# A change to a kernel

A Trainium2 kernel in Tile for eight cores. Each change is traced through the code before it is run; then its result is given, and at the end why.

## The inputs

From the reference program:

~~~python
D_MODEL = 1024
BATCH = 1
SEQ = 1024
DEPTH = 1
CHUNK = 64
LEFT_CHUNKS = 8
BAND = (LEFT_CHUNKS + 1) * CHUNK
ATT_HEADS = 8
ATT_HEAD_DIM = 64
ATT_WIDTH = ATT_HEADS * ATT_HEAD_DIM
MAX_REL = 128
LRU_WIDTH = D_MODEL
LRU_BLOCKS = 16
LRU_BLOCK = LRU_WIDTH // LRU_BLOCKS
CONV_WIDTH = 4
LRU_C = 8.0
D_FF = 2816
N_SUB = 3
EPS = 1e-6
PROJ_SIZES = (ATT_WIDTH, ATT_WIDTH, ATT_WIDTH, LRU_WIDTH, LRU_WIDTH, D_MODEL, D_MODEL)
PROJ_WIDTH = sum(PROJ_SIZES)
kernel_name = "hybrid_chunked_attn_rglru_macaron_block"
_drawn_inputs = setup_float32
def setup_float32(seed: int = 0) -> dict:
    key = jax.random.key(0)
    ks = jax.random.split(key, 24)
    L, D, F, W = DEPTH, D_MODEL, D_FF, LRU_WIDTH
    nrm = lambda k, shape, fan_in: jax.random.normal(k, shape, jnp.float32) * (fan_in ** -0.5)
    u = jax.random.uniform(ks[20], (L, W), jnp.float32, 0.9, 0.999)
    p = u ** (1.0 / LRU_C)
    lam = jnp.log(p) - jnp.log1p(-p)
    return {
        "x": jax.random.normal(ks[0], (BATCH, SEQ, D), jnp.float32),
        "c": jax.random.normal(ks[1], (BATCH, D), jnp.float32),
        "w_ada": nrm(ks[2], (L, D, N_SUB * 3 * D), D) * 0.5,
        "b_ada": 0.02 * jax.random.normal(ks[3], (L, N_SUB * 3 * D), jnp.float32),
        "norm_pre": 1.0 + 0.05 * jax.random.normal(ks[4], (L, N_SUB, D), jnp.float32),
        "norm_post": 1.0 + 0.05 * jax.random.normal(ks[5], (L, N_SUB, D), jnp.float32),
        "ffn1_w_gu": nrm(ks[6], (L, D, 2 * F), D),
        "ffn1_w_down": nrm(ks[7], (L, F, D), F),
        "w_in": nrm(ks[8], (L, D, PROJ_WIDTH), D),
        "rel_bias": 0.5 * jax.random.normal(ks[9], (L, ATT_HEADS, 2 * MAX_REL + 1), jnp.float32),
        "conv_w": nrm(ks[10], (L, CONV_WIDTH, W), CONV_WIDTH),
        "conv_b": 0.02 * jax.random.normal(ks[11], (L, W), jnp.float32),
        "lru_wa": nrm(ks[12], (L, LRU_BLOCKS, LRU_BLOCK, LRU_BLOCK), LRU_BLOCK),
        "lru_ba": 0.02 * jax.random.normal(ks[13], (L, W), jnp.float32),
        "lru_wx": nrm(ks[14], (L, LRU_BLOCKS, LRU_BLOCK, LRU_BLOCK), LRU_BLOCK),
        "lru_bx": 0.02 * jax.random.normal(ks[15], (L, W), jnp.float32),
        "lru_lambda": lam,
        "w_att_o": nrm(ks[16], (L, ATT_WIDTH, D), ATT_WIDTH),
        "w_rec_o": nrm(ks[17], (L, W, D), W),
        "w_out": nrm(ks[18], (L, D, D), D),
        "ffn2_w_gu": nrm(ks[19], (L, D, 2 * F), D),
        "ffn2_w_down": nrm(ks[21], (L, F, D), F),
    }
def setup_float32(seed=0):
    import zlib
    import numpy as np
    out = dict(_drawn_inputs(seed))
    spreads = {}
    factors = {'norm_post': 3.156, 'rel_bias': 3.193, 'conv_b': 3.043, 'lru_ba': 26.935, 'lru_bx': 8.0}
    for name, (base, spread) in spreads.items():
        noise = np.random.default_rng([zlib.crc32(name.encode()), seed]).standard_normal(out[name].shape)
        drawn = base * np.exp(spread * noise) if base else spread * noise
        out[name] = __import__('jax').numpy.asarray(drawn.astype(out[name].dtype))
    for name, factor in factors.items():
        out[name] = (out[name] * factor).astype(out[name].dtype)
    return out
def setup_inputs():
    return {k: jnp.asarray(v).astype(jnp.bfloat16) for k, v in setup_float32(0).items()}
~~~

## The kernel

This version passes the check below.

~~~python
import concourse.bass as bass
from concourse import mybir
from concourse.kernels.custom_comms.operand import DstId, get_peer_info, remote_transfer
from concourse.libnrt import PhysicalAddress, logical_to_physical_core_id
BF = mybir.dt.bfloat16
F32 = mybir.dt.float32
ACTF = mybir.ActivationFunctionType
ALU = mybir.AluOpType
AX = mybir.AxisListType
EIGHT = ("core_a", "core_b", "hbm")
D = 1024
DFF = 2816
FL = DFF // 8
EPS = 1e-6
NEG = -1.0e30
def input_shard_spec():
    return {
        "x": (None, EIGHT, None),
        "c": (None, EIGHT),
        "w_ada": (None, EIGHT, None),
        "rel_bias": (None, EIGHT, None),
        "conv_w": (None, None, EIGHT),
        "conv_b": (None, EIGHT),
        "lru_wa": (None, EIGHT, None, None),
        "lru_ba": (None, EIGHT),
        "lru_wx": (None, EIGHT, None, None),
        "lru_bx": (None, EIGHT),
        "lru_lambda": (None, EIGHT),
    }
def kernel(tc, ins, outs):
    nc = tc.nc
    out = outs[0]
    GROUP = [list(range(8))]
    pid = nc.sync.partition_id()
    from contextlib import ExitStack
    with ExitStack() as es:
        P = lambda name, bufs=1, **k: es.enter_context(tc.sbuf_pool(name=name, bufs=bufs, **k))
        dst = P("dst")
        cst = P("cst")
        wts = P("wts")
        reg = P("reg")
        work = P("work", 2)
        psum = es.enter_context(tc.psum_pool(name="mm", bufs=4))
        psum2 = es.enter_context(tc.psum_pool(name="mm2", bufs=2))
        es.enter_context(tc.manual_schedule(engines={mybir.EngineType.PE}))
        hta = dst.tile([128, 8, 8, 128], BF, name="hta")
        htb = dst.tile([128, 8, 8, 128], BF, name="htb")
        ract = dst.tile([128, 22, 128], BF, name="ract")
        rrec = dst.tile([128, 8, 128], BF, name="rrec")
        rg = dst.tile([128, 8, 256], BF, name="rg")
        ratt = dst.tile([128, 4, 128], BF, name="ratt")
        rmod0 = dst.tile([128, 8, 16], F32, name="rmod0")
        rmod1 = dst.tile([128, 8, 56], F32, name="rmod1")
        def after(dma, *insts):
            for i in insts:
                tc.add_manual_dep(dma.ins, i.ins.name, mybir.DependencyInfo(mybir.DependencyClass.Sync, mybir.DependencyReason.DATA),
                                  reason="load behind the exchange")
        def behind(inst, prev):
            tc.add_manual_dep(inst.ins, prev.ins.name, mybir.DependencyInfo(mybir.DependencyClass.NoSync, mybir.DependencyReason.DATA),
                              reason="issue order")
            return inst
        xb0 = cst.tile([128, 1024], BF, name="xb0")
        nc.sync.dma_start(out=xb0[:], in_=ins["x"][0])
        ccol = cst.tile([128, 1], BF, name="ccol")
        nc.sync.dma_start(out=ccol[:], in_=ins["c"][0].rearrange("(p o) -> p o", o=1))
        rb = cst.tile([1, 257], BF, name="rb")
        rflip = cst.tile([128, 2], BF, name="rflip")
        ada = wts.tile([128, 9216], BF, name="ada", tag="A")
        nc.sync.dma_start(out=ada[:, 0:2048], in_=ins["w_ada"][0][:, 0:2048])
        def load_gu(name):
            g = wts.tile([128, 8, FL], BF, name=name + "g", tag="wg")
            u = wts.tile([128, 8, FL], BF, name=name + "u", tag="wu")
            src = ins[name][0]
            d = nc.sync.dma_start(out=g[:], in_=src[:, bass.ds(pid * FL, FL)].rearrange("(k p) f -> p k f", p=128))
            second = lambda: nc.sync.dma_start(out=u[:], in_=src[:, bass.ds(pid * FL + DFF, FL)].rearrange("(k p) f -> p k f", p=128))
            return g, u, d, second
        wg1, wu1, _, load_u1 = load_gu("ffn1_w_gu")
        vrow = cst.tile([128, 128], BF, name="vrow")
        nc.sync.dma_start(out=vrow[0:72, :], in_=ins["b_ada"][0].rearrange("(j p) -> j p", p=128))
        nc.sync.dma_start(out=vrow[72:96, :], in_=ins["norm_pre"][0].rearrange("s (j p) -> (s j) p", p=128))
        nc.sync.dma_start(out=vrow[96:120, :], in_=ins["norm_post"][0].rearrange("s (j p) -> (s j) p", p=128))
        def load_down(name, *behind):
            t = reg.tile([128, 22, 1024], BF, name=name, offset=0)
            src = ins[name][0].rearrange("(R t q) d -> t R q d", t=22, q=16)
            for a in range(22):
                after(nc.sync.dma_start(out=t[:, a, :], in_=src[a]), *behind)
            return t
        vrow2 = cst.tile([8, 128], BF, name="vrow2")
        wina = wts.tile([128, 8, 384], BF, name="wina")
        winb = wts.tile([128, 8, 320], BF, name="winb")
        win = ins["w_in"][0]
        def load_win(dst_ap, base, n):
            d = nc.sync.dma_start(out=dst_ap, in_=win[:, bass.ds(pid * n + base, n)].rearrange("(k p) f -> p k f", p=128))
            after(d, lastac)
        def load_mixer():
            load_win(wina[:, :, 128:256], 1536, 128)
            load_win(wina[:, :, 0:64], 0, 64)
            load_win(wina[:, :, 64:128], 512, 64)
            load_win(wina[:, :, 256:384], 2560, 128)
            load_win(winb[:, :, 0:64], 1024, 64)
            load_win(winb[:, :, 64:192], 3584, 128)
            load_win(winb[:, :, 192:320], 4608, 128)
        ident = cst.tile([128, 128], BF, name="ident")
        anti = cst.tile([128, 128], BF, name="anti")
        halfi = cst.tile([128, 128], BF, name="halfi")
        ones = cst.tile([128, 128], BF, name="ones")
        nhalf = cst.tile([128, 1], F32, name="nhalf")
        warm = cst.tile([128, 1], F32, name="warm")
        nc.vector.memset(nhalf[:], -0.5)
        nc.scalar.activation(out=warm[:], in_=nhalf[:], func=ACTF.Silu)
        nc.vector.memset(ident[:], 0.0)
        nc.vector.memset(ones[:], 1.0)
        nc.vector.memset(anti[:], 0.0)
        nc.vector.memset(halfi[:], 0.0)
        for t, v, pat, base in ((ident, 1.0, -1, 0), (anti, 1.0, 1, -127), (halfi, 0.5, -1, 0)):
            nc.gpsimd.affine_select(out=t[:], in_=t[:], compare_op=ALU.not_equal, fill=v, base=base,
                                    pattern=[[pat, 128]], channel_multiplier=1)
        bh = cst.tile([128, 640], BF, name="bh")
        wab = cst.tile([128, 128], BF, name="wab")
        wxb = cst.tile([128, 128], BF, name="wxb")
        def load_small():
            nc.sync.dma_start(out=rflip[:], in_=ins["rel_bias"][0, 0, 0:256].rearrange("(a p) -> p a", p=128))
            nc.sync.dma_start(out=rb[:], in_=ins["rel_bias"][0])
            nc.sync.dma_start(out=vrow2[0:4, :], in_=ins["conv_w"][0])
            for i, n in enumerate(["conv_b", "lru_ba", "lru_bx", "lru_lambda"]):
                nc.sync.dma_start(out=vrow2[4 + i:5 + i, :], in_=ins[n][:, :])
            nc.gpsimd.memset(wab[:], 0.0)
            nc.gpsimd.memset(wxb[:], 0.0)
            for b in range(2):
                s = slice(64 * b, 64 * b + 64)
                nc.sync.dma_start(out=wab[s, s], in_=ins["lru_wa"][0, b])
                nc.sync.dma_start(out=wxb[s, s], in_=ins["lru_wx"][0, b])
        def position_bias():
            rrow = cst.tile([1, 768], BF, name="rrow")
            rr = nc.vector.tensor_copy(out=rrow[:, 0:512], in_=rb[:, 256:257].to_broadcast([1, 512]))
            behind(rr, last0[2])
            pfl = psum.tile([1, 256], F32, name="pfl", tag="mm")
            nc.tensor.matmul(pfl[:, 0:128], lhsT=rflip[:, 1:2], rhs=anti[:], start=True, stop=True)
            nc.tensor.matmul(pfl[:, 128:256], lhsT=rflip[:, 0:1], rhs=anti[:], start=True, stop=True)
            nc.vector.tensor_copy(out=rrow[:, 512:768], in_=pfl[:])
            rdram = nc.dram_tensor("rdram", [768], BF)
            nc.sync.dma_start(out=rdram[:].rearrange("(o n) -> o n", o=1), in_=rrow[:])
            hankel = bass.AP(tensor=rdram, offset=0, ap=[[1, 128], [1, 640]])
            nc.sync.dma_start(out=bh[:], in_=hankel)
        es.enter_context(tc.collective(
            replica_groups=GROUP,
            shared_outs=[hta[:], htb[:], ract[:], rrec[:], rg[:], ratt[:], rmod0[:], rmod1[:]],
            sems=28,
        ))
        cc = tc._current_collective
        semi = iter(cc.sems)
        def send(dst_ap, src_ap, acq, **kw):
            s = next(semi)
            inc = cc.remote_dma_broadcast_einops(dst_ap, src_ap, remote_sem=s, **kw)
            cc.wait_inc(s, inc, acquire=[acq])
        def rsqrt(ms):
            r = work.tile([128, 1], F32, name="rstd")
            nc.gpsimd.tensor_tensor(out=r[:], in0=ms, in1=nhalf[:], op=ALU.pow)
            return r
        PIECES = ((0, 1), (1, 3), (3, 6), (6, 8))
        def keep_warm(n):
            pw = psum2.tile([128, 512], F32, name="pw", tag="ps")
            for i in range(n):
                nc.tensor.matmul(pw[:], lhsT=ident[:], rhs=xb0[:, 0:512], start=True, stop=True)
        def transposes(srcs, scl, shf, hsrc, ht):
            last = []
            for n, (k0, k1) in enumerate(PIECES):
                pt = psum.tile([128, k1 - k0, 128], F32, name="ptn", tag="mm")
                for kk in range(k0, k1):
                    for i, (xs, dg) in enumerate(srcs):
                        nc.tensor.matmul(pt[:, kk - k0, :], lhsT=xs[:, kk * 128:(kk + 1) * 128], rhs=dg[:], start=(i == 0), stop=(i == len(srcs) - 1))
                if scl is None:
                    eng = nc.scalar.copy if n % 2 else nc.vector.tensor_copy
                    last.append(eng(out=hsrc[:, k0:k1, :], in_=pt[:]))
                else:
                    for kk in range(k0, k1):
                        o = hsrc[:, kk, :]
                        sc, sf = scl[:, kk:kk + 1], shf[:, kk:kk + 1]
                        if n % 2:
                            last.append(nc.scalar.activation(out=o, in_=pt[:, kk - k0, :], func=ACTF.Identity, scale=sc, bias=sf))
                        else:
                            last.append(nc.vector.tensor_scalar(out=o, in0=pt[:, kk - k0, :], scalar1=sc, scalar2=sf, op0=ALU.mult, op1=ALU.add))
                dv = ht[:, :, k0:k1, :]
                send(dv.rearrange("p r k t -> p r (k t)"), hsrc[:, k0:k1, :].rearrange("p k t -> p (k t)"), dv,
                     repeat="R p f -> S p R f")
            return last
        cact = cst.tile([128, 1], BF, name="cact")
        nc.scalar.activation(out=cact[:], in_=ccol[:], func=ACTF.Silu)
        hs0 = work.tile([128, 8, 128], BF, name="hs", tag="hs", bufs=1)
        junk = work.tile([128, 1024], BF, name="junk", tag="junk", bufs=1)
        ss0 = cst.tile([128, 1], F32, name="ss0")
        ss1 = cst.tile([128, 1], F32, name="ss1")
        nc.scalar.activation(out=junk[:, 0:512], in_=xb0[:, 0:512], func=ACTF.Square, accum_out=ss0[:])
        nc.vector.scalar_tensor_tensor(out=junk[:, 512:1024], in0=xb0[:, 512:1024], scalar=1.0, in1=xb0[:, 512:1024],
                                       op0=ALU.mult, op1=ALU.mult, accum_out=ss1[:])
        nc.vector.tensor_scalar_add(out=ss1[:], in0=ss1[:], scalar1=D * EPS)
        sxx = cst.tile([128, 1], F32, name="sxx0")
        nc.vector.tensor_scalar(out=sxx[:], in0=ss0[:], scalar1=ss1[:], scalar2=1.0 / D, op0=ALU.add, op1=ALU.mult)
        r0 = rsqrt(sxx[:])
        dg0 = work.tile([128, 128], BF, name="dgn")
        nc.vector.tensor_scalar_mul(out=dg0[:], in0=ident[:], scalar1=r0[:])
        def ada_piece(j0, j1, rm):
            n = j1 - j0
            pm = psum.tile([128, n], F32, name="pm", tag="mm")
            for j in range(n):
                nc.tensor.matmul(pm[:, j:j + 1], lhsT=ada[:, (j0 + j) * 128:(j0 + j + 1) * 128], rhs=cact[:], start=True, stop=True)
            sm = cst.tile([128, n], F32, name=f"sm{j0}")
            cp = nc.vector.tensor_copy(out=sm[:], in_=pm[:])
            send(rm[:], sm[:], rm[:], repeat="R p f -> S p R f")
            return cp
        smc = ada_piece(0, 16, rmod0)
        last0 = transposes([(xb0, dg0)], None, None, hs0, hta)
        after(load_u1(), *last0)
        mod = cst.tile([128, 72], F32, name="mod")
        scl0 = cst.tile([128, 8], F32, name="scl0")
        arrived = []
        def bulk1():
            d = nc.sync.dma_start(out=ada[:, 2048:9216], in_=ins["w_ada"][0][:, 2048:9216])
            after(d, *arrived)
            load_small()
            return load_down("ffn1_w_down", *arrived)
        wreco = wts.tile([128, 8, 1024], BF, name="wreco")
        watto = wts.tile([128, 4, 1024], BF, name="watto")
        pvec = psum.tile([128, 128], F32, name="pvec", tag="mm")
        nc.tensor.matmul(pvec[:, 0:120], lhsT=vrow[0:120, :], rhs=ident[0:120, 0:120], start=True, stop=True)
        vec = cst.tile([128, 128], F32, name="vec")
        nc.vector.tensor_copy(out=vec[:, 0:120], in_=pvec[:, 0:120])
        def mod_finish(j0, j1, rm):
            nc.vector.tensor_reduce(out=mod[:, j0:j1], in_=rm[:].rearrange("p r j -> p j r"), axis=AX.X, op=ALU.add)
            nc.vector.tensor_add(out=mod[:, j0:j1], in0=mod[:, j0:j1], in1=vec[:, j0:j1])
        scl = [scl0] + [cst.tile([128, 8], F32, name=f"scl{s}") for s in (1, 2)]
        gcol = [cst.tile([128, 8], F32, name=f"gcol{s}") for s in range(3)]
        grow = [cst.tile([128, 1024], BF, name=f"grow{s}") for s in range(3)]
        shf = [mod[:, 24 * s:24 * s + 8] for s in range(3)]
        def mk_scl(s):
            nc.vector.scalar_tensor_tensor(out=scl[s][:], in0=mod[:, 24 * s + 8:24 * s + 16], scalar=1.0,
                                           in1=vec[:, 72 + 8 * s:80 + 8 * s], op0=ALU.add, op1=ALU.mult)
        def mk_gate(s):
            nc.vector.scalar_tensor_tensor(out=gcol[s][:], in0=mod[:, 24 * s + 16:24 * s + 24], scalar=(0.5, 1.0, 0.5)[s],
                                           in1=vec[:, 96 + 8 * s:104 + 8 * s], op0=ALU.mult, op1=ALU.mult)
            dgg = work.tile([128, 8, 128], BF, name="dgg", tag="junk", bufs=1)
            nc.vector.tensor_tensor(out=dgg[:], in0=ident[:].unsqueeze(1).to_broadcast([128, 8, 128]),
                                    in1=gcol[s][:].unsqueeze(2).to_broadcast([128, 8, 128]), op=ALU.mult)
            pb = psum2.tile([128, 1024], F32, name="pb", tag="ps")
            for h in range(2):
                nc.tensor.matmul(pb[:, h * 512:(h + 1) * 512], lhsT=ones[:], rhs=dgg[:, 4 * h:4 * h + 4, :], start=True, stop=True)
            nc.scalar.copy(out=grow[s][:], in_=pb[:])
        mod_finish(0, 16, rmod0)
        mk_scl(0)
        for k in range(8):
                v = hta[:, :, k, :]
                i = nc.vector.tensor_scalar(out=v, in0=v, scalar1=scl[0][:, k:k + 1], scalar2=shf[0][:, k:k + 1], op0=ALU.mult, op1=ALU.add)
                if k == 0:
                    arrived.append(i)
        wd1 = bulk1()
        dcw = cst.tile([128, 4, 128], BF, name="dcw")
        hba = cst.tile([128, 2], F32, name="hba")
        sp = cst.tile([128, 1], F32, name="sp")
        ch = cst.tile([128, 1], F32, name="ch")
        nch = cst.tile([128, 1], F32, name="nch")
        def lru_vectors():
            pvec = psum.tile([128, 128], F32, name="pvec", tag="mm")
            nc.tensor.matmul(pvec[:, 0:8], lhsT=vrow2[:], rhs=ident[0:8, 0:8], start=True, stop=True)
            nc.vector.tensor_copy(out=vec[:, 120:128], in_=pvec[:, 0:8])
            for j in range(4):
                nc.vector.tensor_scalar_mul(out=dcw[:, j, :], in0=ident[:], scalar1=vec[:, 120 + j:121 + j])
            nc.vector.tensor_scalar_mul(out=hba[:], in0=vec[:, 125:127], scalar1=0.5)
            nc.scalar.activation(out=sp[:], in_=vec[:, 127:128], func=ACTF.Softplus, scale=-1.0)
            nc.vector.tensor_scalar_mul(out=ch[:], in0=sp[:], scalar1=-4.0)
            nc.vector.tensor_scalar_mul(out=nch[:], in0=sp[:], scalar1=2.0)
        TS = ((0, 8), (8, 16), (16, 22))
        def ffn_up(ht, wg, wu, hook=None, g_first=False):
            tiles = []
            def g_mm(i, ks):
                t0, t1 = TS[i]
                m = (t1 - t0) * 16
                if len(tiles) <= i:
                    tiles.append((m, [psum.tile([128, 512], F32, name="pg", tag="mm") for _ in range(2)]))
                for k in ks:
                    for h in range(2):
                        nc.tensor.matmul(tiles[i][1][h][0:m, :], lhsT=wg[:, k, t0 * 16:t1 * 16], rhs=ht[:, 4 * h:4 * h + 4, k, :], start=(k == 0), stop=(k == 7))
            def u_mm(i, ks, pu):
                t0, t1 = TS[i]
                m = (t1 - t0) * 16
                for k in ks:
                    for h in range(2):
                        nc.tensor.matmul(pu[0:m, h, :], lhsT=wu[:, k, t0 * 16:t1 * 16], rhs=ht[:, 4 * h:4 * h + 4, k, :], start=(k == 0), stop=(k == 7))
            if g_first:
                g_mm(0, range(8))
                g_mm(1, range(8))
            for i, (t0, t1) in enumerate(TS):
                if i == 2 and hook is not None:
                    hook()
                cs = slice(t0 * 16, t1 * 16)
                pu = psum2.tile([128, 2, 512], F32, name="pu", tag="ps")
                for k in range(8):
                    if not (g_first and i < 2):
                        g_mm(i, (k,))
                    u_mm(i, (k,), pu)
                m, pg = tiles[i]
                ac = work.tile([128, 1024], BF, name="ac")
                for h in range(2):
                    sg = work.tile([128, 512], BF, name="sg")
                    nc.scalar.activation(out=sg[0:m, :], in_=pg[h][0:m, :], func=ACTF.Silu)
                    la = nc.vector.tensor_tensor(out=ac[0:m, h * 512:(h + 1) * 512], in0=pu[0:m, h, :], in1=sg[0:m, :], op=ALU.mult)
                dv = ract[:, t0:t1, :]
                send(dv, ac[0:m].rearrange("p (s f) -> p s f", s=8), dv, rearrange="R (t q) S f -> S (R q) t f", sizes=dict(q=16))
            return la
        COLSF = (slice(0, 512), slice(512, 896), slice(896, 1024))
        COLSM = (slice(0, 512), slice(512, 768), slice(768, 1024))
        def out_tiles(cols):
            return [psum.tile([128, c.stop - c.start], F32, name="py", tag="mm") for c in cols]
        def ffn_down(wd, hook=None):
            py = out_tiles(COLSF)
            for i, (t0, t1, h) in enumerate(((0, 8, 0), (8, 16, 0), (0, 16, 1), (16, 22, 0), (16, 22, 1), (0, 22, 2))):
                for t in range(t0, t1):
                    nc.tensor.matmul(py[h][:], lhsT=ract[:, t, :], rhs=wd[:, t, COLSF[h]], start=(t == 0), stop=(t == 21))
                if hook is not None:
                    hook(i)
            return py
        def norm_chain(py, hcs, s, x_f, x_b, sxx, xname, final=False):
            ssy = work.tile([128, 3], F32, name="ssy", bufs=1)
            syy = work.tile([128, 3], F32, name="syy", bufs=1)
            sxy = work.tile([128, 3], F32, name="sxy", bufs=1)
            yg = work.tile([128, 1024], BF, name="yg", bufs=1)
            sy0 = work.tile([128, 1], F32, name="sy0", bufs=1)
            def sq_y(h):
                junk = work.tile([128, 512], BF, name="junka", tag="junka")
                nc.scalar.activation(out=junk[:, 0:py[h].shape[1]], in_=py[h][:], func=ACTF.Square, scale=1.0 / 32, accum_out=ssy[:, h:h + 1])
            def gated(h):
                return nc.vector.tensor_tensor(out=yg[:, hcs[h]], in0=py[h][:], in1=grow[s][:, hcs[h]], op=ALU.mult)
            def cross(h):
                junk = work.tile([128, 512], BF, name="junkv", tag="junkv")
                nc.vector.scalar_tensor_tensor(out=junk[:, 0:py[h].shape[1]], in0=yg[:, hcs[h]], scalar=2.0 / D, in1=x_b[:, hcs[h]],
                                               op0=ALU.mult, op1=ALU.mult, accum_out=sxy[:, h:h + 1])
            def sq_yg(h):
                junk = work.tile([128, 512], BF, name="junka", tag="junka")
                nc.scalar.activation(out=junk[:, 0:py[h].shape[1]], in_=yg[:, hcs[h]], func=ACTF.Square, scale=1.0 / 32, accum_out=syy[:, h:h + 1])
            sq_y(0)
            gated(0)
            nc.vector.tensor_scalar_add(out=sy0[:], in0=ssy[:, 0:1], scalar1=EPS)
            if not final:
                sq_yg(0)
                cross(0)
            sq_y(1)
            gated(1)
            nc.vector.tensor_add(out=sy0[:], in0=sy0[:], in1=ssy[:, 1:2])
            if not final:
                cross(1)
                nc.vector.tensor_add(out=sxy[:, 0:1], in0=sxy[:, 0:1], in1=sxy[:, 1:2])
            sq_y(2)
            ms = work.tile([128, 1], F32, name="ms")
            nc.vector.tensor_add(out=ms[:], in0=ssy[:, 2:3], in1=sy0[:])
            r = rsqrt(ms[:])
            gated(2)
            if not final:
                sq_yg(1)
                nc.vector.tensor_add(out=syy[:, 0:1], in0=syy[:, 0:1], in1=syy[:, 1:2])
                sq_yg(2)
                cross(2)
            if final:
                x3 = work.tile([128, 1024], BF, name=xname, tag="junk", bufs=1)
                for h in range(4):
                    hc = slice(h * 256, (h + 1) * 256)
                    nc.vector.scalar_tensor_tensor(out=x3[:, hc], in0=yg[:, hc], scalar=r[:], in1=x_f[:, hc], op0=ALU.mult, op1=ALU.add)
                return x3
            s2 = work.tile([128, 2], F32, name="s2", bufs=1)
            nc.vector.tensor_add(out=s2[:, 1:2], in0=sxy[:, 0:1], in1=sxy[:, 2:3])
            nc.vector.tensor_scalar(out=s2[:, 0:1], in0=syy[:, 0:1], scalar1=syy[:, 2:3], scalar2=r[:], op0=ALU.add, op1=ALU.mult)
            t1 = work.tile([128, 1], F32, name="t1", bufs=1)
            nc.vector.tensor_scalar(out=t1[:], in0=s2[:, 0:1], scalar1=s2[:, 1:2], scalar2=r[:], op0=ALU.add, op1=ALU.mult)
            sxn = cst.tile([128, 1], F32, name="sx" + xname)
            nc.vector.tensor_add(out=sxn[:], in0=t1[:], in1=sxx[:])
            r2 = rsqrt(sxn[:])
            dga = work.tile([128, 128], BF, name="dgna")
            dgb = work.tile([128, 128], BF, name="dgnb")
            nc.vector.tensor_scalar(out=dga[:], in0=ident[:], scalar1=r[:], scalar2=r2[:], op0=ALU.mult, op1=ALU.mult)
            nc.vector.tensor_scalar_mul(out=dgb[:], in0=ident[:], scalar1=r2[:])
            return yg, r, [(yg, dga), (x_b, dgb)], sxn
        def mod_rest():
            ada_piece(16, 72, rmod1)
            lru_vectors()
            position_bias()
        def gates(i):
            if i in (1, 2):
                mk_gate(i - 1)
        lastac = ffn_up(hta, wg1, wu1, mod_rest, g_first=True)
        load_mixer()
        after(nc.sync.dma_start(out=watto[:], in_=ins["w_att_o"][0].rearrange("(p t) d -> p t d", t=4)), lastac)
        mod_finish(16, 72, rmod1)
        mk_scl(1)
        mk_scl(2)
        py1 = ffn_down(wd1, gates)
        wout = wts.tile([128, 8, 1024], BF, name="wout", tag="A")
        yg1, rr1, srcs, sxx1 = norm_chain(py1, COLSF, 0, xb0, xb0, sxx, "x1")
        keep_warm(9)
        hs1 = work.tile([128, 8, 128], BF, name="hs", tag="hs", bufs=1)
        last1 = transposes(srcs, scl[1], shf[1], hs1, htb)
        x1 = cst.tile([128, 1024], F32, name="x1")
        after(nc.scalar.activation(out=warm[:], in_=nhalf[:], func=ACTF.Gelu_apprx_tanh), *last1)
        i = nc.vector.scalar_tensor_tensor(out=x1[:], in0=yg1[:], scalar=rr1[:], in1=xb0[:], op0=ALU.mult, op1=ALU.add)
        after(i, *last1)
        x1b = work.tile([128, 1024], BF, name="xbf", bufs=1)
        nc.vector.tensor_copy(out=x1b[:], in_=x1[:])
        wg2, wu2, d, load_u2 = load_gu("ffn2_w_gu")
        d = (d, load_u2())
        d = (nc.sync.dma_start(out=wreco[:], in_=ins["w_rec_o"][0].rearrange("(k p) d -> p k d", p=128)),) + d + (
            nc.sync.dma_start(out=wout[:], in_=ins["w_out"][0].rearrange("(k p) d -> p k d", p=128)),)
        for i in d:
            after(i, *last1)
        for r, c in ((slice(64, 128), slice(576, 640)), (slice(0, 64), slice(0, 64))):
            after(nc.vector.memset(bh[r, c], NEG), *last1)
        off = [0]
        def rt(shape, dt, name, nbuf=1):
            sz = 1
            for v in shape[1:]:
                sz *= v
            sz *= 4 if dt == F32 else 2
            sz = -(-sz // 32) * 32
            t = [reg.tile(shape, dt, name=f"{name}{i}", offset=off[0] + i * sz) for i in range(nbuf)]
            off[0] += sz * nbuf
            assert off[0] <= 22 * 2048, off[0]
            return t[0] if nbuf == 1 else t
        xrp = rt([128, 1028], BF, "xrp")
        xc = rt([128, 1024], BF, "xc")
        tr = rt([128, 1024], F32, "tr")
        aa = rt([128, 1024], F32, "aa")
        ti = rt([128, 1024], BF, "ti")
        sq = rt([128, 1024], BF, "sq")
        bb = rt([128, 1024], BF, "bb")
        gy = rt([128, 1024], BF, "gy")
        rec = rt([128, 1024], BF, "rec")
        qk = rt([128, 1024], BF, "qk")
        kp = rt([128, 1024], BF, "kp")
        vv = rt([128, 8, 128], BF, "vv")
        gs = rt([128, 8, 256], BF, "gs")
        ats = rt([64, 8, 128], BF, "ats")
        pe = rt([128, 640], BF, "pe", 3)
        pT = rt([128, 5, 128], BF, "pT", 2)
        after(nc.vector.memset(xrp[:, 0:4], 0.0), *last1)
        after(nc.vector.memset(kp[64:128, :], 0.0), *last1)
        after(nc.vector.memset(vv[:, :, 64:128], 0.0), *last1)
        keep_warm(4)
        pxr = [psum.tile([128, 512], F32, name="pxr", tag="mm") for _ in range(2)]
        pqk = [psum.tile([128, 512], F32, name="pqk", tag="mm") for _ in range(2)]
        pyr = psum2.tile([128, 2, 512], F32, name="pyr", tag="ps")
        for k in range(8):
            for lo, pp in ((128, (pxr[0][:], pxr[1][:])), (0, (pqk[0][:], pqk[1][:])), (256, (pyr[:, 0, :], pyr[:, 1, :]))):
                for h in range(2):
                    nc.tensor.matmul(pp[h], lhsT=wina[:, k, lo:lo + 128], rhs=htb[:, 4 * h:4 * h + 4, k, :], start=(k == 0), stop=(k == 7))
        nc.vector.tensor_copy(out=xrp[:, 4:516], in_=pxr[0][:])
        nc.scalar.copy(out=xrp[:, 516:1028], in_=pxr[1][:])
        for h in range(2):
            hs = slice(h * 512, (h + 1) * 512)
            nc.scalar.activation(out=qk[:, hs], in_=pqk[h][:], func=ACTF.Copy, scale=0.125)
            nc.vector.tensor_copy(out=kp[0:64, hs], in_=pqk[h][64:128, :])
        nc.scalar.activation(out=gy[:], in_=pyr[:].rearrange("p h f -> p (h f)"), func=ACTF.Gelu_apprx_tanh)
        def vproj(R):
            pv = psum.tile([128, 320], F32, name="pv", tag="mm")
            for k in range(8):
                nc.tensor.matmul(pv[:], lhsT=htb[:, R, k, :], rhs=winb[:, k, :], start=(k == 0), stop=(k == 7))
            nc.vector.tensor_copy(out=vv[:, R, 0:64], in_=pv[:, 0:64].rearrange("p (q t) -> p t q", t=4))
            return nc.scalar.activation(out=gs[:, R, :], in_=pv[:, 64:320], func=ACTF.Tanh, scale=0.5)
        span = lambda R: (max(0, R - 4), R + 1 - max(0, R - 4))
        def scores(R):
            b0, nb = span(R)
            nk = nb * 128
            j0 = (b0 - (R - 4)) * 128
            ps = psum2.tile([128, 640], F32, name="ps", tag="ps")
            for a, b in ((0, min(nk, 512)), (512, nk)):
                if b <= a:
                    continue
                nc.tensor.matmul(ps[:, a:b], lhsT=qk[:, R * 128:(R + 1) * 128], rhs=kp[:, b0 * 128 + a:b0 * 128 + b], start=True, stop=False)
                nc.tensor.matmul(ps[:, a:b], lhsT=anti[:], rhs=bh[:, j0 + a:j0 + b], start=False, stop=True)
            nm = work.tile([128, 1], F32, name="nm")
            nc.vector.reduce_max(out=nm[:], in_=ps[:, 0:nk], axis=AX.X, negate=True)
            su = work.tile([128, 1], F32, name="su")
            ex = nc.scalar.activation(out=pe[R % 3][:, 0:nk], in_=ps[:, 0:nk], func=ACTF.Exp, bias=nm[:], accum_out=su[:])
            ri = work.tile([128, 1], F32, name="ri")
            nc.vector.reciprocal(out=ri[:], in_=su[:])
            dg = work.tile([128, 128], BF, name="dga", bufs=3)
            nc.vector.tensor_scalar_mul(out=dg[:], in0=ident[:], scalar1=ri[:])
            return dg, su, ex
        def ptrans(R, dg):
            b0, nb = span(R)
            for a, b in ((0, min(nb, 4)), (4, nb)):
                if b <= a:
                    continue
                ptp = psum.tile([128, 4, 128], F32, name="ptp", tag="mm")
                for kb in range(a, b):
                    nc.tensor.matmul(ptp[:, kb - a, :], lhsT=pe[R % 3][:, kb * 128:(kb + 1) * 128], rhs=dg[:], start=True, stop=True)
                if a == 0:
                    tail = nc.scalar.copy(out=pT[R % 2][:, a:b, :], in_=ptp[:, 0:b - a, :])
                else:
                    nc.vector.tensor_copy(out=pT[R % 2][:, a:b, :], in_=ptp[:, 0:b - a, :])
            return tail
        def pvmul(R):
            b0, nb = span(R)
            po = psum.tile([128, 128], F32, name="po", tag="mm")
            for kb in range(nb):
                nc.tensor.matmul(po[:], lhsT=vv[:, b0 + kb, :], rhs=pT[R % 2][:, kb, :], start=(kb == 0), stop=(kb == nb - 1))
            nc.vector.tensor_copy(out=ats[:, R, :], in_=po[0:64, :])
        vproj(0)
        for h in range(2):
            pc = psum.tile([128, 512], F32, name="pc", tag="mm")
            for j in range(4):
                nc.tensor.matmul(pc[:], lhsT=dcw[:, j, :], rhs=xrp[:, h * 512 + 1 + j:h * 512 + 513 + j], start=(j == 0), stop=(j == 3))
            nc.vector.tensor_scalar_add(out=xc[:, h * 512:(h + 1) * 512], in0=pc[:], scalar1=vec[:, 124:125])
        dgs = {}
        def gate_mm(h):
            hs = slice(h * 512, (h + 1) * 512)
            for w, o, b in ((wab, tr, 0), (wxb, ti, 1)):
                pr = psum.tile([128, 512], F32, name="pr", tag="mm")
                nc.tensor.matmul(pr[:], lhsT=w[:], rhs=xc[:, hs], start=True, stop=True)
                nc.scalar.activation(out=o[:, hs], in_=pr[:], func=ACTF.Tanh, scale=0.5, bias=hba[:, b:b + 1])
        dgs[0], _, ex0 = scores(0)
        gate_mm(0)
        t1 = vproj(1)
        gate_mm(1)
        dgs[1], _, ex1 = scores(1)
        for h in range(2):
            hs = slice(h * 512, (h + 1) * 512)
            nc.scalar.activation(out=bb[:, hs], in_=tr[:, hs], func=ACTF.Tanh, scale=nch[:], bias=nch[:])
        root = behind(nc.scalar.activation(out=sq[:], in_=bb[:], func=ACTF.Sqrt, scale=0.25), t1)
        pre = behind(nc.scalar.activation(out=warm[:], in_=nhalf[:], func=ACTF.Exp), root)
        behind(ex0, pre)
        behind(ex1, pre)
        for R in (2, 3, 4, 5):
            behind(vproj(R), ex1)
        for h in range(2):
            hs = slice(h * 512, (h + 1) * 512)
            behind(nc.scalar.activation(out=aa[:, hs], in_=tr[:, hs], func=ACTF.Exp, scale=ch[:], bias=ch[:]), ex1)
            nc.vector.scalar_tensor_tensor(out=xc[:, hs], in0=ti[:, hs], scalar=1.0, in1=xc[:, hs], op0=ALU.add, op1=ALU.mult)
            nc.gpsimd.tensor_tensor(out=xc[:, hs], in0=xc[:, hs], in1=sq[:, hs], op=ALU.mult)
        for R in range(8):
            if R + 2 < 8:
                dgs[R + 2], su7, _ = scores(R + 2)
            tail = ptrans(R, dgs[R])
            if R < 2:
                hs = slice(R * 512, (R + 1) * 512)
                nc.vector.scalar_tensor_tensor(out=bb[:, hs], in0=aa[:, hs], scalar=1.0, in1=xc[:, hs], op0=ALU.add, op1=ALU.mult)
                nc.vector.tensor_tensor_scan(out=tr[:, hs], data0=aa[:, hs], data1=bb[:, hs], initial=tr[:, 511:512] if R else 0.0, op0=ALU.mult, op1=ALU.add)
                nc.gpsimd.tensor_tensor(out=rec[:, hs], in0=tr[:, hs], in1=gy[:, hs], op=ALU.mult)
            if R == 2:
                send(rrec[:], rec[:].rearrange("p (s f) -> p s f", s=8), rrec[:], rearrange="R p S f -> S p R f")
            if R + 6 < 8:
                vproj(R + 6)
            if R == 3:
                send(rg[:], gs[:], rg[:], rearrange="R p S f -> S p R f")
            if R >= 1:
                pvmul(R - 1)
        pvmul(7)
        send(ratt[:], ats[:], ratt[:], rearrange="R (t q) S f -> S (R q) t f", sizes=dict(q=16))
        behind(nc.scalar.activation(out=warm[:], in_=nhalf[:], func=ACTF.Silu), tail)
        prec = psum2.tile([128, 2, 512], F32, name="prec", tag="ps")
        m12 = [work.tile([128, 1024], BF, name=f"m{i}", bufs=1) for i in range(2)]
        for h in range(2):
            for k in range(8):
                nc.tensor.matmul(prec[:, h, :], lhsT=rrec[:, k, :], rhs=wreco[:, k, h * 512:(h + 1) * 512], start=(k == 0), stop=(k == 7))
        g4 = lambda ap: ap.rearrange("p (r f) -> p r f", r=4)
        for h in range(2):
            nc.vector.scalar_tensor_tensor(out=g4(m12[0][:, h * 512:(h + 1) * 512]), in0=rg[:, 4 * h:4 * h + 4, 128:256], scalar=1.0,
                                           in1=g4(prec[:, h, :]), op0=ALU.add, op1=ALU.mult)
        mgT = work.tile([128, 8, 128], BF, name="mgT", bufs=1)
        for h in range(2):
            pa = psum.tile([128, 512], F32, name="pa", tag="mm")
            for t in range(4):
                nc.tensor.matmul(pa[:], lhsT=ratt[:, t, :], rhs=watto[:, t, h * 512:(h + 1) * 512], start=(t == 0), stop=(t == 3))
            nc.vector.scalar_tensor_tensor(out=g4(m12[1][:, h * 512:(h + 1) * 512]), in0=rg[:, 4 * h:4 * h + 4, 0:128], scalar=1.0,
                                           in1=g4(pa[:]), op0=ALU.add, op1=ALU.mult)
        for h in range(2):
            pt = psum.tile([128, 4, 128], F32, name="ptm", tag="mm")
            for k in range(4):
                kk = 4 * h + k
                for i in range(2):
                    nc.tensor.matmul(pt[:, k, :], lhsT=m12[i][:, kk * 128:(kk + 1) * 128], rhs=halfi[:], start=(i == 0), stop=(i == 1))
            nc.vector.tensor_copy(out=mgT[:, 4 * h:4 * h + 2, :], in_=pt[:, 0:2, :])
            nc.scalar.copy(out=mgT[:, 4 * h + 2:4 * h + 4, :], in_=pt[:, 2:4, :])
        py2 = out_tiles(COLSM)
        for h in range(3):
            for k in range(8):
                nc.tensor.matmul(py2[h][:], lhsT=mgT[:, k, :], rhs=wout[:, k, COLSM[h]], start=(k == 0), stop=(k == 7))
        yg2, rr2, srcs, sxx2 = norm_chain(py2, COLSM, 1, x1, x1b, sxx1, "x2")
        keep_warm(9)
        hs2 = work.tile([128, 8, 128], BF, name="hs", tag="hs", bufs=1)
        last2 = transposes(srcs, scl[2], shf[2], hs2, hta)
        x2 = cst.tile([128, 1024], F32, name="x2")
        after(nc.vector.scalar_tensor_tensor(out=x2[:], in0=yg2[:], scalar=rr2[:], in1=x1[:], op0=ALU.mult, op1=ALU.add), *last2)
        wd2 = load_down("ffn2_w_down", *last2)
        keep_warm(4)
        ffn_up(hta, wg2, wu2)
        py3 = ffn_down(wd2, lambda i: mk_gate(2) if i == 1 else None)
        x3 = norm_chain(py3, COLSF, 2, x2, None, None, "x3", final=True)
        nc.sync.dma_start(out=out[0, 0:128, :], in_=x3[:])
        ov = out[0].rearrange("(r p) d -> p r d", p=128)
        o3 = [htb[:, 2 * h:2 * h + 2].rearrange("p r k t -> p (r k t)").rearrange("p (r f) -> p r f", r=8) for h in range(4)]
        osem = [next(semi) for _ in range(4)]
        for arm in tc.SwitchCoreId([mybir.EngineType.Pool], n=512):
            rank = arm.logical % 8
            root = PhysicalAddress.from_phys(logical_to_physical_core_id(arm.logical - rank, arm.node_id_4), node_id=arm.node_id_4)
            for h in range(4 if rank else 0):
                cc.remote_dma_fused([remote_transfer(
                    dst_ids=[DstId(rid=root.rid, pnc=root.pnc)], dma_engine_mask=get_peer_info(arm.pa, root).peer_dma_mask,
                    remote_sem=osem[h].sem, src=x3[:, h * 256:(h + 1) * 256], dst=o3[h][:, rank, :])])
            if rank == 0:
                peers = [PhysicalAddress.from_phys(logical_to_physical_core_id(arm.logical + r, arm.node_id_4), node_id=arm.node_id_4) for r in range(1, 8)]
                inc = sum(bin(get_peer_info(p, root).peer_dma_mask).count("1") for p in peers)
                for h in range(4):
                    cc.wait_inc(osem[h], inc, acquire=[o3[h]])
        for h in range(4):
            nc.sync.dma_start(out=ov[:, 1:8, h * 256:(h + 1) * 256], in_=o3[h][:, 1:8])
~~~

## The check

Each version is built for the chip and then run in the instruction-level simulator with its race detector on. The run must end, and the outputs must be finite and agree with the reference within bounds. A version can fail by a data race, a semaphore race, a deadlock, NaN or inf, wrong values, a read of memory that it has not written, or a refusal by the build. The simulator fills memory that was never written with NaN and refuses most reads of bytes that still belong to an earlier tile. Tile gives a tile its slot at its first write; tiles of one tag take their slots in the order in which the code first writes them, while other ready work may be reordered; a deadlock over slots is found when the kernel is built. The race detector takes semaphore waits and drains, with what follows from them, as order. Queue order serves between TensorE's matmuls and transposes, except in the row-tile case below; on another engine it does not order a compute instruction's write after an earlier compute instruction's read, whatever the distance. It also counts as data races, when nothing orders them, two engines on one PSUM bank and 32-partition quadrant, reads included; two matmuls from different row tiles of one tiling mode into one bank and quadrant; and two Pool instructions in which different Q7 cores both read or both write the same 16 partitions, the cores being counted from each operand's start partition. A wait on an engine's compute instruction covers its earlier compute instructions. Most reads of SBUF or PSUM bytes last written under another tensor's name are refused, padding included.

## Change 1, to the kernel above

~~~diff
--- before.py
+++ after.py
@@ -324,58 +324,58 @@
             sxy = work.tile([128, 3], F32, name="sxy", bufs=1)
             yg = work.tile([128, 1024], BF, name="yg", bufs=1)
             sy0 = work.tile([128, 1], F32, name="sy0", bufs=1)
-            def sq_y(h):
+            w = lambda h: hcs[h].stop - hcs[h].start
+            dve, act = [], []
+            def run(seq, inst):
+                if seq:
+                    behind(inst, seq[-1])
+                seq.append(inst)
+            def square(dst_t, src, h):
                 junk = work.tile([128, 512], BF, name="junka", tag="junka")
-                nc.scalar.activation(out=junk[:, 0:py[h].shape[1]], in_=py[h][:], func=ACTF.Square, scale=1.0 / 32, accum_out=ssy[:, h:h + 1])
+                run(act, nc.scalar.activation(out=junk[:, 0:w(h)], in_=src, func=ACTF.Square, scale=1.0 / 32, accum_out=dst_t[:, h:h + 1]))
             def gated(h):
-                return nc.vector.tensor_tensor(out=yg[:, hcs[h]], in0=py[h][:], in1=grow[s][:, hcs[h]], op=ALU.mult)
+                run(dve, nc.vector.tensor_tensor(out=yg[:, hcs[h]], in0=py[h][:], in1=grow[s][:, hcs[h]], op=ALU.mult))
             def cross(h):
                 junk = work.tile([128, 512], BF, name="junkv", tag="junkv")
-                nc.vector.scalar_tensor_tensor(out=junk[:, 0:py[h].shape[1]], in0=yg[:, hcs[h]], scalar=2.0 / D, in1=x_b[:, hcs[h]],
-                                               op0=ALU.mult, op1=ALU.mult, accum_out=sxy[:, h:h + 1])
-            def sq_yg(h):
-                junk = work.tile([128, 512], BF, name="junka", tag="junka")
-                nc.scalar.activation(out=junk[:, 0:py[h].shape[1]], in_=yg[:, hcs[h]], func=ACTF.Square, scale=1.0 / 32, accum_out=syy[:, h:h + 1])
-            sq_y(0)
-            gated(0)
-            nc.vector.tensor_scalar_add(out=sy0[:], in0=ssy[:, 0:1], scalar1=EPS)
+                run(dve, nc.vector.scalar_tensor_tensor(out=junk[:, 0:w(h)], in0=yg[:, hcs[h]], scalar=2.0 / D, in1=x_b[:, hcs[h]],
+                                                        op0=ALU.mult, op1=ALU.mult, accum_out=sxy[:, h:h + 1]))
+            add = lambda o, i0, i1: run(dve, nc.vector.tensor_add(out=o, in0=i0, in1=i1))
+            ms = work.tile([128, 1], F32, name="ms")
+            for h in range(3):
+                square(ssy, py[h][:], h)
+                if h == 1:
+                    if not final:
+                        square(syy, yg[:, hcs[0]], 0)
+                elif h == 2:
+                    add(ms[:], sy0[:], ssy[:, 2:3])
+                    r = rsqrt(ms[:])
+                gated(h)
+                if h == 0:
+                    run(dve, nc.vector.tensor_scalar_add(out=sy0[:], in0=ssy[:, 0:1], scalar1=EPS))
+                elif h == 1:
+                    add(sy0[:], sy0[:], ssy[:, 1:2])
+                if not final:
+                    cross(h)
             if not final:
-                sq_yg(0)
-                cross(0)
-            sq_y(1)
-            gated(1)
-            nc.vector.tensor_add(out=sy0[:], in0=sy0[:], in1=ssy[:, 1:2])
-            if not final:
-                cross(1)
-                nc.vector.tensor_add(out=sxy[:, 0:1], in0=sxy[:, 0:1], in1=sxy[:, 1:2])
-            sq_y(2)
-            ms = work.tile([128, 1], F32, name="ms")
-            nc.vector.tensor_add(out=ms[:], in0=ssy[:, 2:3], in1=sy0[:])
-            r = rsqrt(ms[:])
-            gated(2)
-            if not final:
-                sq_yg(1)
-                nc.vector.tensor_add(out=syy[:, 0:1], in0=syy[:, 0:1], in1=syy[:, 1:2])
-                sq_yg(2)
-                cross(2)
+                for h in (1, 2):
+                    square(syy, yg[:, hcs[h]], h)
+                    add(sxy[:, 0:1], sxy[:, 0:1], sxy[:, h:h + 1])
+                    add(syy[:, 0:1], syy[:, 0:1], syy[:, h:h + 1])
             if final:
                 x3 = work.tile([128, 1024], BF, name=xname, tag="junk", bufs=1)
                 for h in range(4):
                     hc = slice(h * 256, (h + 1) * 256)
                     nc.vector.scalar_tensor_tensor(out=x3[:, hc], in0=yg[:, hc], scalar=r[:], in1=x_f[:, hc], op0=ALU.mult, op1=ALU.add)
                 return x3
-            s2 = work.tile([128, 2], F32, name="s2", bufs=1)
-            nc.vector.tensor_add(out=s2[:, 1:2], in0=sxy[:, 0:1], in1=sxy[:, 2:3])
-            nc.vector.tensor_scalar(out=s2[:, 0:1], in0=syy[:, 0:1], scalar1=syy[:, 2:3], scalar2=r[:], op0=ALU.add, op1=ALU.mult)
             t1 = work.tile([128, 1], F32, name="t1", bufs=1)
-            nc.vector.tensor_scalar(out=t1[:], in0=s2[:, 0:1], scalar1=s2[:, 1:2], scalar2=r[:], op0=ALU.add, op1=ALU.mult)
+            nc.vector.tensor_scalar(out=t1[:], in0=syy[:, 0:1], scalar1=r[:], scalar2=sxy[:, 0:1], op0=ALU.mult, op1=ALU.add)
             sxn = cst.tile([128, 1], F32, name="sx" + xname)
-            nc.vector.tensor_add(out=sxn[:], in0=t1[:], in1=sxx[:])
+            nc.vector.tensor_scalar(out=sxn[:], in0=t1[:], scalar1=r[:], scalar2=sxx[:], op0=ALU.mult, op1=ALU.add)
             r2 = rsqrt(sxn[:])
             dga = work.tile([128, 128], BF, name="dgna")
             dgb = work.tile([128, 128], BF, name="dgnb")
             nc.vector.tensor_scalar(out=dga[:], in0=ident[:], scalar1=r[:], scalar2=r2[:], op0=ALU.mult, op1=ALU.mult)
-            nc.vector.tensor_scalar_mul(out=dgb[:], in0=ident[:], scalar1=r2[:])
+            nc.scalar.activation(out=dgb[:], in_=ident[:], func=ACTF.Copy, scale=r2[:])
             return yg, r, [(yg, dga), (x_b, dgb)], sxn
         def mod_rest():
             ada_piece(16, 72, rmod1)
@@ -393,7 +393,7 @@
         py1 = ffn_down(wd1, gates)
         wout = wts.tile([128, 8, 1024], BF, name="wout", tag="A")
         yg1, rr1, srcs, sxx1 = norm_chain(py1, COLSF, 0, xb0, xb0, sxx, "x1")
-        keep_warm(9)
+        keep_warm(12)
         hs1 = work.tile([128, 8, 128], BF, name="hs", tag="hs", bufs=1)
         last1 = transposes(srcs, scl[1], shf[1], hs1, htb)
         x1 = cst.tile([128, 1024], F32, name="x1")
@@ -440,7 +440,7 @@
         after(nc.vector.memset(xrp[:, 0:4], 0.0), *last1)
         after(nc.vector.memset(kp[64:128, :], 0.0), *last1)
         after(nc.vector.memset(vv[:, :, 64:128], 0.0), *last1)
-        keep_warm(4)
+        keep_warm(8)
         pxr = [psum.tile([128, 512], F32, name="pxr", tag="mm") for _ in range(2)]
         pqk = [psum.tile([128, 512], F32, name="pqk", tag="mm") for _ in range(2)]
         pyr = psum2.tile([128, 2, 512], F32, name="pyr", tag="ps")
@@ -581,13 +581,13 @@
             for k in range(8):
                 nc.tensor.matmul(py2[h][:], lhsT=mgT[:, k, :], rhs=wout[:, k, COLSM[h]], start=(k == 0), stop=(k == 7))
         yg2, rr2, srcs, sxx2 = norm_chain(py2, COLSM, 1, x1, x1b, sxx1, "x2")
-        keep_warm(9)
+        keep_warm(12)
         hs2 = work.tile([128, 8, 128], BF, name="hs", tag="hs", bufs=1)
         last2 = transposes(srcs, scl[2], shf[2], hs2, hta)
         x2 = cst.tile([128, 1024], F32, name="x2")
         after(nc.vector.scalar_tensor_tensor(out=x2[:], in0=yg2[:], scalar=rr2[:], in1=x1[:], op0=ALU.mult, op1=ALU.add), *last2)
         wd2 = load_down("ffn2_w_down", *last2)
-        keep_warm(4)
+        keep_warm(8)
         ffn_up(hta, wg2, wu2)
         py3 = ffn_down(wd2, lambda i: mk_gate(2) if i == 1 else None)
         x3 = norm_chain(py3, COLSF, 2, x2, None, None, "x3", final=True)
~~~

### Trace

1. Hunks in order.
 - In `norm_chain`, `w(h)` replaces `py[h].shape[1]`. `run` strings the DVE instructions and the ACT squares into two lists with `behind` edges.
 - The order becomes a loop over h. ACT: y0, y1, yg0, y2, yg1, yg2. The tiles are `ssy`, `syy`, `sxy`, `sy0`, `ms`, `yg`, tags `junka` and `junkv`, and the PSUM tiles `py[0..2]`.
 - `s2` is removed. `t1` and `sxn` are computed by two fused `tensor_scalar` instructions.
 - `dgb` moves from DVE to an ACT `Copy` with `scale=r2[:]`.
 - `keep_warm(9)` becomes 12 twice, and `keep_warm(4)` becomes 8 twice, on the tag `ps`.

2. Widths. For `COLSF` w gives 512, 384, 128, and for `COLSM` 512, 256, 256. `out_tiles` creates tiles of exactly `c.stop - c.start`, so in and out shapes match. The largest fits the `[128, 512]` junk tiles.

3. Does a `behind` edge point backwards and close a cycle? `run` always makes the newly traced instruction depend on `seq[-1]`.
 - First call, DVE list: gated0, sy0+EPS, cross0, gated1, sy0+=ssy1, cross1, ms, gated2, cross2, sxy+=1, syy+=1, sxy+=2, syy+=2.
 - ACT list: sq y0, sq y1, sq yg0, sq y2, sq yg1, sq yg2.
 - Cross edges, among others: sy0+EPS needs sq y0; sq yg0 needs gated0; sy0+=ssy1 needs sq y1; ms needs sq y2; sq yg1 needs gated1; sq yg2 needs gated2; syy+=1 needs sq yg1; syy+=2 needs sq yg2. Each goes from earlier to later in the trace.
 Both lists advance through the same h order, so no circle forms. `rsqrt` on Pool reads `ms`, and none of its inputs lies behind its output's readers.

4. Can junk slots block? `junka` has two buffers, first written in the ACT list order, which is also the trace order. The third, for yg0, takes the slot of y0; its only user is the completed y0 square. `junkv` is written by cross0, cross1, cross2, in list order. The slots are released by instructions earlier in the same list, so the edges and the slots agree.

5. PSUM. `sq y(h)` on ACT and `gated(h)` on DVE both read bank `py[h]`, and the Trainium skill (PSUM) says two readers on one bank and quadrant collide too. The DVE list alone does not separate gated1 from sq y1: gated1 is only behind cross0. What separates them is the tracker that serialises same-bank accesses of two engines. The accesses are traced square first, then gated, for each h. For h=2 the chain adds more order, since gated2 follows ms, which waits on ssy[2]. The three tiles sit in different banks, so sq y1 beside gated0 is harmless.

6. Does a NoSync edge leave a true dependency unprotected? Several neighbours carry data: gated2 then cross2 over `yg[:, hcs[2]]`; in the final call sy0+=ssy1 then ms over `sy0`. The skill's VectorE page warns that DRAIN does not make a same-engine read after write safe, so these need a semaphore. The tile access history records the read after write when each instruction is traced, before `run` calls `behind`. `add_manual_dep` then records an additional edge. Nothing printed removes the tracked one, so the wait is still generated. How the builder merges two edges on one pair is not printed; it remains the point of least certainty.

7. Reads before writes. `ms` adds `sy0` and `ssy[:,2:3]`. `sy0` = ssy0+EPS at h=0, plus ssy1 at h=1; `ssy[2]` is written by the square at the head of h=2. At the tail, h=1 adds sxy[1], syy[1]; h=2 adds sxy[2], syy[2]. sxy columns come from cross0..2. syy[0] comes from the square at h=1, and syy[1] and syy[2] from the tail squares, each traced before its add. Every column is written once, then read. In the final call `x_b` is None, but `cross` and the syy squares stay under `if not final`. `r` is bound at h=2 and survives the loop.

8. Arithmetic. Before: s2[0] = (Σsyy)·r, s2[1] = Σsxy, t1 = (s2[0]+s2[1])·r, sxn = t1+sxx. After: t1 = Σsyy·r + Σsxy, sxn = t1·r + sxx. Both give r²Σsyy + rΣsxy + sxx. The `1/32` squared gives 1/D and `2.0 / D` is unchanged. EPS enters `ms` once, and sxx carries its own. The sums stay in F32 and only the rounding order moves.

9. New operands. `scalar1=r[:]` with `scalar2=sxy[:, 0:1]`, and `r[:]` with `sxx[:]`, are F32 pairs, as the shared pointer-scalar dtype demands. All start at partition 0, so no quadrant mismatch arises. In-place adds on single columns pair identical elements. `nc.scalar.activation(out=dgb[:], in_=ident[:], func=ACTF.Copy, scale=r2[:])`: the Trainium skill (ScalarE) allows a per-partition pointer scale and says a plain copy is in every table set. The output is BF16 in SBUF, so the PSUM word rule does not apply. ident times r2 per row equals the former result.

10. `dga` on DVE and `dgb` on ACT write different tags, and the matmuls in `transposes` read both; each gets its tracked wait. `dgnb` with two buffers is written once per call, in order.

11. `keep_warm`. Twelve matmuls of 512 columns write one 2 KiB bank with `start=True`, all from `ident` and `xb0`, and nothing reads `pw`. TensorE queue order serves between them and no row tile differs. `xb0` is a cst tile, still alive at the last call. `pw` takes a `ps` slot; at the first call the holders are the `pb` tiles, freed by `nc.scalar.copy(out=grow[s][:], ...)`. Those copies are not in the ACT list and wait on nothing behind `pw`. At the second the holders are `ps` of scores and `prec`, freed by softmax and m12 reads. The count changes no slot.

12. Reuse over calls. `yg` with one buffer is read by the x1 update, which waits on `last1`, itself made by `transposes` before norm 2. Norm 2's gated0 waits on that release. No wait on a remote semaphore lies in the removed lines, so `send` keeps its sequence.

13. Weighing: no step reached a failure. The riskiest new access is cross2 reading `yg` directly after gated2 with a NoSync edge on the same pair; the tracked read-after-write wait closes it. Second is the pointer scale on `Copy`, which ACTIVATE's operands cover. The forecast is a pass.

Verdict before the run: it passes the check (chance of passing: 84 in 100).

### Result

The version passed the check.

## Why change 1 passed

A near version read memory that it had not written, or went out of bounds:

~~~text
concourse.bass_interp.WorkerFailure: Worker process crashed during simulation: 3 (exit code 1), 4 (exit code 1), 5 (exit code 1), 8 (exit code 1)
Worker 3 raised RuntimeError: Attempt to read data for sbuf tensor yg_613 (id: 79) accessed memory that's uninitialized
(The other workers' errors are in this exception's `raised`, and on stderr.)
~~~

From that version to this one:

~~~diff
--- before.py
+++ after.py
@@ -344,28 +344,22 @@
             for h in range(3):
                 square(ssy, py[h][:], h)
-                if h < 2 and not final:
-                    square(syy, yg[:, hcs[h]], h) if h == 0 and hcs is COLSF else None
+                if h == 1:
+                    if not final:
+                        square(syy, yg[:, hcs[0]], 0)
+                elif h == 2:
+                    add(ms[:], sy0[:], ssy[:, 2:3])
+                    r = rsqrt(ms[:])
+                gated(h)
+                if h == 0:
+                    run(dve, nc.vector.tensor_scalar_add(out=sy0[:], in0=ssy[:, 0:1], scalar1=EPS))
+                elif h == 1:
+                    add(sy0[:], sy0[:], ssy[:, 1:2])
+                if not final:
+                    cross(h)
             if not final:
-                for h in range(3):
-                    if not (h == 0 and hcs is COLSF):
-                        square(syy, yg[:, hcs[h]], h)
-            gated(0)
-            run(dve, nc.vector.tensor_scalar_add(out=sy0[:], in0=ssy[:, 0:1], scalar1=EPS))
-            if not final and hcs is COLSF:
-                cross(0)
-            gated(1)
-            if not final and hcs is not COLSF:
-                cross(0)
-            add(sy0[:], sy0[:], ssy[:, 1:2])
-            add(ms[:], sy0[:], ssy[:, 2:3])
-            r = rsqrt(ms[:])
-            gated(2)
-            if not final:
-                cross(1)
-                cross(2)
-                add(sxy[:, 0:1], sxy[:, 0:1], sxy[:, 1:2])
-                add(syy[:, 0:1], syy[:, 0:1], syy[:, 1:2])
-                add(sxy[:, 0:1], sxy[:, 0:1], sxy[:, 2:3])
-                add(syy[:, 0:1], syy[:, 0:1], syy[:, 2:3])
+                for h in (1, 2):
+                    square(syy, yg[:, hcs[h]], h)
+                    add(sxy[:, 0:1], sxy[:, 0:1], sxy[:, h:h + 1])
+                    add(syy[:, 0:1], syy[:, 0:1], syy[:, h:h + 1])
             if final:
                 x3 = work.tile([128, 1024], BF, name=xname, tag="junk", bufs=1)
~~~

The place that could most easily have broken is the read of `yg` by the mean-square instructions. Tile draws dependencies from the access history in trace order, so a read traced before its writer gets no wait on it.

In the passing version `gated(0)` is traced at h=0. `square(syy, yg[:, hcs[0]], 0)` comes at h=1, after `square(ssy, py[1][:], 1)`. `gated(1)` and `gated(2)` are traced in the loop, and the tail `for h in (1, 2): square(syy, yg[:, hcs[h]], h)` follows. Each of the three reads has its writer behind it, so each carries a real wait, which the `behind` edges neither supply nor remove.

The near version traced all three `syy` squares before any `gated` call: for `COLSF`, h=0 inside the loop and h=1, 2 just after it; for `COLSM`, all three after it. In the first norm `yg` then had no writer at all. Its message, `yg_613` "accessed memory that's uninitialized", fits that, though it names no instruction; the first-norm square is the likely reader. The deciding rule comes from how Tile records dependencies, confirmed by the message. In the kernel before change 1, `gated(0)` preceded `sq_yg(0)`, and `gated(1)` and `gated(2)` preceded `sq_yg(1)` and `sq_yg(2)`.

On a chip. No chip run of this version is shown, and a pass in the simulator leaves that open.

The trace in hindsight. The forecast was right. Step 3 decided it: "sq yg0 needs gated0", with every edge running from earlier to later in the trace. Step 13 ranked a different `yg` read, cross2 after gated2, as riskiest.

Step 7 is false in "Every column is written once, then read": `sxy[:, 0:1]` and `syy[:, 0:1]` are each written three times, once by the accumulator output and twice by the adds.

Step 11 is false in "At the second the holders are `ps` of scores and `prec`": the second of the four calls is the first `keep_warm(8)`, and its holders are the later `pb` and the first `pw`. The quoted holders belong to the third call.

Step 6 left unprinted how two edges on one pair merge; the pass settles that the wait survives here. The result also settles the slots.

To carry over. When helper calls are regrouped under Tile, check for each tile read that its writer is still traced earlier, since an order edge added by hand creates no data dependency on a writer traced later.
